# # Splitting the SSD mixer's group-norm step into a scaling step and a separate high/low split step, with new places in the schedule for the split step

A Trainium2 kernel in raw Bass, reviewed for correctness before it was run.

## The reference

~~~python
import math
import jax, jax.numpy as jnp
from jax import lax
import numpy as np
D_MODEL = 1024
BATCH = 1
SEQ = 512
DEPTH = 2
CHUNK = 64
EPS = 1e-6
HEAD_DIM = 64
A_HEADS = 8
A_KV_HEADS = 2
A_WINDOW = 128
A_WIN_CHUNKS = A_WINDOW // CHUNK
A_WIDTH = A_HEADS * HEAD_DIM
N_BUCKETS = 32
MAX_DISTANCE = 128
R_HEADS = 4
R_QK_DIM = 64
R_V_DIM = 128
R_WIDTH = R_HEADS * R_V_DIM
S_HEADS = 8
S_HEAD_DIM = 64
S_D_INNER = S_HEADS * S_HEAD_DIM
S_STATE = 64
S_GROUPS = 2
S_CONV = 4
S_XBC = S_D_INNER + 2 * S_GROUPS * S_STATE
D_MIX = A_WIDTH + R_WIDTH + S_D_INNER
IN_SPLITS = (A_HEADS * HEAD_DIM, A_KV_HEADS * HEAD_DIM, A_KV_HEADS * HEAD_DIM,
             R_HEADS * R_QK_DIM, R_HEADS * R_QK_DIM, R_WIDTH, R_WIDTH,
             S_D_INNER, S_XBC, S_HEADS)
D_IN = sum(IN_SPLITS)
FFN_DIM = 2816
FFN_CONV = 3
kernel_name = 'hybrid_swa_retention_ssd_convffn'
def rms_norm(x, g):
    xf = x.astype(jnp.float32)
    y = xf * lax.rsqrt(jnp.mean(xf * xf, axis=-1, keepdims=True) + EPS)
    return (y * g.astype(jnp.float32)).astype(x.dtype)
def causal_dwconv(x, w, b):
    K = w.shape[0]
    S = x.shape[1]
    xp = jnp.pad(x, ((0, 0), (K - 1, 0), (0, 0)))
    y = b
    for k in range(K):
        y = y + w[k] * xp[:, k:k + S]
    return y
def t5_bucket(rel):
    nb = N_BUCKETS // 2
    n = -rel
    ret = jnp.where(n < 0, nb, 0)
    n = jnp.abs(n)
    max_exact = nb // 2
    nf = jnp.maximum(n, 1).astype(jnp.float32)
    large = max_exact + (jnp.log(nf / max_exact) / math.log(MAX_DISTANCE / max_exact)
                         * (nb - max_exact)).astype(jnp.int32)
    large = jnp.minimum(large, nb - 1)
    return ret + jnp.where(n < max_exact, n, large)
def rotary(x, pos):
    half = x.shape[-1] // 2
    inv = 10000.0 ** (-jnp.arange(half, dtype=jnp.float32) / half)
    ang = pos.astype(jnp.float32)[:, None] * inv[None, :]
    cos = jnp.cos(ang)[None, :, None, :]
    sin = jnp.sin(ang)[None, :, None, :]
    xf = x.astype(jnp.float32)
    x1, x2 = xf[..., :half], xf[..., half:]
    return jnp.concatenate([x1 * cos - x2 * sin, x1 * sin + x2 * cos], axis=-1).astype(x.dtype)
def band_keys(t, nc):
    tp = jnp.pad(t, ((0, 0), (A_WIN_CHUNKS - 1, 0), (0, 0), (0, 0), (0, 0)))
    return jnp.concatenate([tp[:, i:i + nc] for i in range(A_WIN_CHUNKS)], axis=2)
def swa_sink_attention(q, k, v, sinks, attn_bias):
    Bn, S, _ = q.shape
    nc = S // CHUNK
    G = A_HEADS // A_KV_HEADS
    qc = q.reshape(Bn, nc, CHUNK, A_KV_HEADS, G, HEAD_DIM)
    kb = band_keys(k.reshape(Bn, nc, CHUNK, A_KV_HEADS, HEAD_DIM), nc)
    vb = band_keys(v.reshape(Bn, nc, CHUNK, A_KV_HEADS, HEAD_DIM), nc)
    logits = jnp.einsum('bcqhgd,bckhd->bchgqk', qc, kb).astype(jnp.float32) * (HEAD_DIM ** -0.5)
    logits = logits + attn_bias.reshape(A_KV_HEADS, G, CHUNK, A_WIN_CHUNKS * CHUNK)[None, None]
    kchunk = jnp.arange(A_WIN_CHUNKS * CHUNK) // CHUNK
    valid = (jnp.arange(nc)[:, None] + kchunk[None, :] - (A_WIN_CHUNKS - 1)) >= 0
    logits = jnp.where(valid[None, :, None, None, None, :], logits, -1e30)
    sink = jnp.broadcast_to(sinks.astype(jnp.float32).reshape(A_KV_HEADS, G)[None, None, :, :, None, None],
                            logits.shape[:-1] + (1,))
    p = jax.nn.softmax(jnp.concatenate([logits, sink], axis=-1), axis=-1)[..., :-1]
    out = jnp.einsum('bchgqk,bckhd->bcqhgd', p.astype(v.dtype), vb)
    return out.reshape(Bn, S, A_WIDTH)
def retention(q, k, v, g, gn_g):
    Bn, S, _ = q.shape
    nc = S // CHUNK
    pos = jnp.arange(S)
    q = rotary(q.reshape(Bn, S, R_HEADS, R_QK_DIM), pos)
    k = rotary(k.reshape(Bn, S, R_HEADS, R_QK_DIM), pos) * (R_QK_DIM ** -0.5)
    qc = q.reshape(Bn, nc, CHUNK, R_HEADS, R_QK_DIM)
    kc = k.reshape(Bn, nc, CHUNK, R_HEADS, R_QK_DIM)
    vc = v.reshape(Bn, nc, CHUNK, R_HEADS, R_V_DIM)
    log_gamma = jnp.log(1.0 - 2.0 ** (-5.0 - jnp.arange(R_HEADS, dtype=jnp.float32)))
    idx = jnp.arange(CHUNK, dtype=jnp.float32)
    diff = idx[:, None] - idx[None, :]
    decay_in = jnp.exp(log_gamma[:, None, None] * jnp.maximum(diff, 0.0)) * (diff >= 0)
    scores = jnp.einsum('bclhd,bcshd->bchls', qc, kc).astype(jnp.float32) * decay_in[None, None]
    y_in = jnp.einsum('bchls,bcshe->bclhe', scores, vc.astype(jnp.float32))
    k_decay = jnp.exp(log_gamma[:, None] * (CHUNK - 1 - idx)[None, :])
    kv = jnp.einsum('bcshd,bcshe->bchde', kc.astype(jnp.float32) * k_decay.T[None, None, :, :, None],
                    vc.astype(jnp.float32))
    chunk_decay = jnp.exp(log_gamma * CHUNK)[None, :, None, None]
    def step(R, kv_c):
        return chunk_decay * R + kv_c, R
    R0 = jnp.zeros((Bn, R_HEADS, R_QK_DIM, R_V_DIM), jnp.float32)
    _, R_prev = lax.scan(step, R0, jnp.moveaxis(kv, 1, 0))
    R_prev = jnp.moveaxis(R_prev, 0, 1)
    q_decay = jnp.exp(log_gamma[:, None] * (idx + 1.0)[None, :])
    y_cross = jnp.einsum('bclhd,bchde->bclhe', qc.astype(jnp.float32), R_prev) * q_decay.T[None, None, :, :, None]
    y = y_in + y_cross
    mu = jnp.mean(y, axis=-1, keepdims=True)
    var = jnp.mean(jnp.square(y - mu), axis=-1, keepdims=True)
    yn = ((y - mu) * lax.rsqrt(var + EPS)).reshape(Bn, S, R_WIDTH) * gn_g.astype(jnp.float32)
    return (jax.nn.silu(g.astype(jnp.float32)) * yn).astype(v.dtype)
def ssd_mixer(z, xbc, dt_raw, conv_w, conv_b, dt_bias, A_log, D_skip, norm_g):
    Bn, S, _ = z.shape
    nc = S // CHUNK
    HPG = S_HEADS // S_GROUPS
    xbc = jax.nn.silu(causal_dwconv(xbc, conv_w, conv_b))
    xs, Bm, Cm = jnp.split(xbc, [S_D_INNER, S_D_INNER + S_GROUPS * S_STATE], axis=-1)
    xs = xs.reshape(Bn, nc, CHUNK, S_GROUPS, HPG, S_HEAD_DIM).astype(jnp.float32)
    Bm = Bm.reshape(Bn, nc, CHUNK, S_GROUPS, S_STATE).astype(jnp.float32)
    Cm = Cm.reshape(Bn, nc, CHUNK, S_GROUPS, S_STATE).astype(jnp.float32)
    dt = jax.nn.softplus(dt_raw.astype(jnp.float32) + dt_bias.astype(jnp.float32))
    A = -jnp.exp(A_log.astype(jnp.float32))
    dt = dt.reshape(Bn, nc, CHUNK, S_GROUPS, HPG)
    a_cum = jnp.cumsum(dt * A.reshape(S_GROUPS, HPG), axis=2)
    xdt = xs * dt[..., None]
    causal = jnp.tril(jnp.ones((CHUNK, CHUNK), bool))[None, None, :, :, None, None]
    seg = a_cum[:, :, :, None] - a_cum[:, :, None, :]
    Lmat = jnp.exp(jnp.where(causal, seg, -jnp.inf))
    CB = jnp.einsum('bclgn,bcsgn->bclsg', Cm, Bm)
    y_diag = jnp.einsum('bclsgj,bcsgjp->bclgjp', CB[..., None] * Lmat, xdt)
    decay_states = jnp.exp(a_cum[:, :, -1:] - a_cum)
    states = jnp.einsum('bclgn,bclgjp->bcgjpn', Bm, xdt * decay_states[..., None])
    chunk_decay = jnp.exp(a_cum[:, :, -1])
    def step(hs, inp):
        st, dec = inp
        return dec[..., None, None] * hs + st, hs
    h0 = jnp.zeros((Bn, S_GROUPS, HPG, S_HEAD_DIM, S_STATE), jnp.float32)
    _, h_prev = lax.scan(step, h0, (jnp.moveaxis(states, 1, 0), jnp.moveaxis(chunk_decay, 1, 0)))
    h_prev = jnp.moveaxis(h_prev, 0, 1)
    y_off = jnp.einsum('bclgn,bcgjpn->bclgjp', Cm, h_prev) * jnp.exp(a_cum)[..., None]
    y = y_diag + y_off + D_skip.astype(jnp.float32).reshape(S_GROUPS, HPG)[:, :, None] * xs
    y = y.reshape(Bn, S, S_D_INNER)
    yg = (y * jax.nn.silu(z.astype(jnp.float32))).reshape(Bn, S, S_GROUPS, S_D_INNER // S_GROUPS)
    yg = yg * lax.rsqrt(jnp.mean(yg * yg, axis=-1, keepdims=True) + EPS)
    return (yg.reshape(Bn, S, S_D_INNER) * norm_g.astype(jnp.float32)).astype(z.dtype)
def conv_ffn(h, w_up, conv_w, conv_b, w_down):
    u = h @ w_up
    a, b = jnp.split(u, 2, axis=-1)
    a = causal_dwconv(a, conv_w, conv_b)
    return (jax.nn.silu(a) * b) @ w_down
def setup_inputs(seed: int = 0) -> dict:
    key = jax.random.key(seed)
    ks = jax.random.split(key, 20)
    f32 = jnp.float32
    def nrm(k, shape, s):
        return jax.random.normal(k, shape, f32) * s
    x = nrm(ks[0], (BATCH, SEQ, D_MODEL), 1.0)
    w_in = nrm(ks[1], (DEPTH, D_MODEL, D_IN), D_MODEL ** -0.5)
    w_out = nrm(ks[2], (DEPTH, D_MIX, D_MODEL), D_MIX ** -0.5)
    norm_mix_g = 1.0 + nrm(ks[3], (DEPTH, D_MODEL), 0.02)
    norm_ffn_g = 1.0 + nrm(ks[4], (DEPTH, D_MODEL), 0.02)
    final_norm_g = 1.0 + nrm(ks[5], (D_MODEL,), 0.02)
    rel_bias = nrm(ks[6], (N_BUCKETS, A_HEADS), 0.5)
    attn_sinks = nrm(ks[7], (DEPTH, A_HEADS), 0.5)
    ret_gn_g = 1.0 + nrm(ks[8], (DEPTH, R_WIDTH), 0.02)
    ssm_conv_w = nrm(ks[9], (DEPTH, S_CONV, S_XBC), S_CONV ** -0.5)
    ssm_conv_b = nrm(ks[10], (DEPTH, S_XBC), 0.01)
    dt0 = jnp.exp(jax.random.uniform(ks[11], (DEPTH, S_HEADS), f32, math.log(1e-3), math.log(1e-1)))
    ssm_dt_bias = dt0 + jnp.log(-jnp.expm1(-dt0))
    ssm_A_log = jnp.log(jax.random.uniform(ks[12], (DEPTH, S_HEADS), f32, 1.0, 16.0))
    ssm_D = 1.0 + nrm(ks[13], (DEPTH, S_HEADS), 0.1)
    ssm_norm_g = 1.0 + nrm(ks[14], (DEPTH, S_D_INNER), 0.02)
    ffn_w_up = nrm(ks[15], (DEPTH, D_MODEL, 2 * FFN_DIM), D_MODEL ** -0.5)
    ffn_conv_w = nrm(ks[16], (DEPTH, FFN_CONV, FFN_DIM), FFN_CONV ** -0.5)
    ffn_conv_b = nrm(ks[17], (DEPTH, FFN_DIM), 0.01)
    ffn_w_down = nrm(ks[18], (DEPTH, FFN_DIM, D_MODEL), FFN_DIM ** -0.5)
    return {'x': x, 'w_in': w_in, 'w_out': w_out, 'norm_mix_g': norm_mix_g,
            'norm_ffn_g': norm_ffn_g, 'final_norm_g': final_norm_g, 'rel_bias': rel_bias,
            'attn_sinks': attn_sinks, 'ret_gn_g': ret_gn_g, 'ssm_conv_w': ssm_conv_w,
            'ssm_conv_b': ssm_conv_b, 'ssm_dt_bias': ssm_dt_bias, 'ssm_A_log': ssm_A_log,
            'ssm_D': ssm_D, 'ssm_norm_g': ssm_norm_g, 'ffn_w_up': ffn_w_up,
            'ffn_conv_w': ffn_conv_w, 'ffn_conv_b': ffn_conv_b, 'ffn_w_down': ffn_w_down}
def reference(x, w_in, w_out, norm_mix_g, norm_ffn_g, final_norm_g, rel_bias, attn_sinks,
              ret_gn_g, ssm_conv_w, ssm_conv_b, ssm_dt_bias, ssm_A_log, ssm_D, ssm_norm_g,
              ffn_w_up, ffn_conv_w, ffn_conv_b, ffn_w_down):
    offs = [int(o) for o in np.cumsum(IN_SPLITS)[:-1]]
    qi = jnp.arange(CHUNK)
    kj = jnp.arange(A_WIN_CHUNKS * CHUNK)
    rel = kj[None, :] - (A_WIN_CHUNKS - 1) * CHUNK - qi[:, None]
    attn_bias = jnp.transpose(rel_bias[t5_bucket(rel)], (2, 0, 1)).astype(jnp.float32)
    for l in range(DEPTH):
        h = rms_norm(x, norm_mix_g[l])
        aq, ak, av, rq, rk, rv, rg, sz, sxbc, sdt = jnp.split(h @ w_in[l], offs, axis=-1)
        ya = swa_sink_attention(aq, ak, av, attn_sinks[l], attn_bias)
        yr = retention(rq, rk, rv, rg, ret_gn_g[l])
        ys = ssd_mixer(sz, sxbc, sdt, ssm_conv_w[l], ssm_conv_b[l], ssm_dt_bias[l],
                       ssm_A_log[l], ssm_D[l], ssm_norm_g[l])
        x = x + jnp.concatenate([ya, yr, ys], axis=-1) @ w_out[l]
        h = rms_norm(x, norm_ffn_g[l])
        x = x + conv_ffn(h, ffn_w_up[l], ffn_conv_w[l], ffn_conv_b[l], ffn_w_down[l])
    return rms_norm(x, final_norm_g)
_drawn_inputs = setup_inputs
def setup_inputs(seed=0):
    import zlib
    import numpy as np
    out = dict(_drawn_inputs(seed))
    spreads = {}
    factors = {'norm_ffn_g': 2.763,
     'final_norm_g': 19.777,
     'attn_sinks': 184.208,
     'ret_gn_g': 5.254,
     'ssm_conv_b': 5.392,
     'ssm_norm_g': 3.806,
     'ffn_conv_b': 8.0,
     'rel_bias': 2.868}
    for name, (base, spread) in spreads.items():
        noise = np.random.default_rng([zlib.crc32(name.encode()), seed]).standard_normal(out[name].shape)
        drawn = base * np.exp(spread * noise) if base else spread * noise
        out[name] = __import__('jax').numpy.asarray(drawn.astype(out[name].dtype))
    for name, factor in factors.items():
        out[name] = (out[name] * factor).astype(out[name].dtype)
    return out
~~~

## The kernel before

This version passed the check below.

Parts that the change does not touch are left out, as marked.

~~~python
import math
import concourse.bass as bass
from concourse import mybir
from contextlib import ExitStack
DEPTH = 2
D, S, P = 1024, 512, 128
KD = D // P
FFN = 2816
FT = FFN // P
HALVES = ((0, 12), (12, 10))
BLK = 128
NB = S // BLK
CH = 64
NCH = S // CH
EPS = 1e-6
NEG = -1e30
TINY = 1e-30
SLOTS = 4
POOL_SQUARES = 2
FIRST_LOADS = "x0 w0 x1 w1 x2 x3 w2 x4 x5 w3 x6 x7".split()
WARM = 6
U_CONV, U_K, U_V, U_Q, U_RK, U_RQ, U_RV = (0, 1, 2, 3, 5, 7), 4, 6, 8, 12, 14, 16
GROUP = 4
CONV_ORDER = (0, 1, 2, 5, 3, 7)
TOKEN_GROUPS = (U_RK, U_RV)
U_Z, U_RG = (20, 21, 22, 23), (24, 25, 26, 27)
N_IN = 28
U_OUT = N_IN
U_UP = [U_OUT + 24, 0]
U_DN = [U_UP[0] + 2 * HALVES[0][1], 0]
U_UP[1] = U_DN[0] + 8
U_DN[1] = U_UP[1] + 2 * HALVES[1][1]
N_UNITS = U_DN[1] + 8
N_EV = N_UNITS - 2
def unit_tiles():
    return [8] * N_IN + [4] * 24 + [8] * 24 + [12] * 8 + [8] * 20 + [10] * 8
def segments():
    units, unit_end = [None] * GROUP, [5, 6, 7, 11]
    pack_end = {0: 1, 1: 2, 2: 3, 3: 4, 4: 8, 5: 9, 6: 10, 7: 11}
    at, n = GROUP * KD, 11
    for u, tiles in enumerate(unit_tiles()[GROUP:], GROUP):
        if u in TOKEN_GROUPS:
            for k in range(SLOTS):
                pack_end[at // 4 + k] = n + 1 + k
                pack_end[at // 4 + SLOTS + k] = n + 8 + k
            units += [None] * GROUP
            unit_end += [n + 5, n + 6, n + 7, n + 11]
            at, n = at + GROUP * KD, n + 11
        if len(units) > u:
            continue
        runs, k = [], 0
        while k < tiles:
            m = min(4 - at % 4, tiles - k)
            n += 1
            runs.append((at // 4, at % 4, k, m))
            at, k = at + m, k + m
            pack_end[(at - 1) // 4] = n
        units.append(runs)
        unit_end.append(n)
    return units, unit_end, [pack_end[i] for i in range(at // 4)], n
SEGS, UNIT_END, PACK_END, N_SEGS = segments()
N_PACKS = len(PACK_END)
SEG0 = 5
SCHEDULE = (
    "G0 G1 G2 G3 H0 H1 NORM DT L0 U0 DX L1 U1 L2 L3 TT TK D4 U2 DTB D5 D6 DTC U3 CR D7 CX D8 CM BC TOL D9 SA0 D10 D11 SB0 SA1 "
    "GQ0 GQ1 GQ2 GQ3 SB1 SA2 LQ0 QE0 LQ1 QE1 LQ2 QE2 LQ3 QE3 SB2 SA3 GV0 GV1 AS0 GV2 GV3 SB3 AE0 AX0 "
    "LV0 VE0 LV1 VE1 LV2 VE2 AT0 AS1 LV3 AE1 VE3 D20 AX1 AV0 D21 ZM0 ZM1 AT1 AS2 AE2 D22 AX2 AV1 SN0 ZM2 "
    "D23 AT2 SX0 ZM3 AS3 AE3 D24 AX3 AV2 SN1 D25 SX1 D26 AT3 D27 AV3 "
    "RT0 D28 RA0 RT1 D29 RB0 RA1 RT2 D30 RQ0 RB1 RA2 RT3 D31 RQ1 RB2 RA3 D32 RQ2 RB3 D33 RQ3 D34 RN0 RM0 "
    "D35 RX0 D36 RL0 RX1 D37 RL1 D38 RX2 D39 RL2 RX3 D40 RL3 D41 D42 D43 D44 D45 D46 D47 D48 D49 D50 D51"
).split()
def step_of(name):
    head = name.rstrip("0123456789")
    return head, int(name[len(head):]) if len(name) > len(head) else 0
BANKS = {
    "NORM": (1,), "DT": (5,), "TK": (4,), "CM": (4, 5), "BC": (0, 2, 3), "SA": (0,), "SB": (1, 4, 5),
    "AS": (0, 1, 4), "AT": (2, 3), "AV": (5,), "SN": (4,),
    "RT": (0,), "RA": (1, 2), "RB": (3, 4, 5), "RN": (0, 1), "RM": (2, 3),
}
def banks_of(name):
    if name == "FNORM":
        return BANKS["NORM"]
    return BANKS[name] if name in BANKS else BANKS.get(step_of(name)[0], ())
def bank_uses():
    count, number = [0] * 6, {}
    for name in SCHEDULE + ["FNORM"]:
        head, idx = step_of(name)
        banks = banks_of(name)
        for i, b in enumerate(banks):
            if idx == NB - 1 and (head, b) in (("SB", 1), ("RB", 5)):
                continue
            number[(name, i)] = count[b]
            count[b] += 1
    return number, count
BANK_USE, BANK_TOTAL = bank_uses()
ACT_LINKS = 5
DVE_LINKS = 86
KB = 256
OFF = {}
def lay(name, at, size):
    OFF[name] = (at, at + size)
    return at + size
_a = lay("xs", 0, 8 * KB)
_a = lay("bc", _a, 4 * KB)
_a = lay("xdt", _a, 2 * KB)
_a = lay("xdec", _a, 2 * KB)
_a = lay("lm", _a, 8 * KB)
_a = lay("cs", _a, 4 * KB)
_a = lay("hst", _a, 2 * KB)
_a = lay("btok", _a, S)
_a = lay("cbm", _a, 2 * S)
_a = lay("dts", _a, S)
_a = lay("crows", _a, 2 * P)
_a = lay("aq", _a, 8 * KB)
_a = lay("ak", _a, CH + S)
_a = lay("av", _a, CH + S)
_a = lay("vwin", _a, 4 * P)
_a = lay("lg", _a, 4 * KB)
_a = lay("pt", _a, 4 * KB)
_a = lay("rk", _a, 4 * KB)
_a = lay("rq", _a, 4 * KB)
ARENA = _a
lay("relh", OFF["lg"][0], 8 + 191)
lay("relt", OFF["lg"][0] + KB, 191)
lay("vtok", OFF["xdec"][0], 8 * KB)
lay("kd", OFF["xdt"][0], KB)
lay("qd", OFF["xdt"][0] + KB, KB)
lay("qk", OFF["rk"][0], 8 * KB)
lay("qkt", OFF["cs"][0], 4 * KB)
assert OFF["qk"][1] == OFF["rq"][1]
lay("rpt", OFF["bc"][0], 2 * KB)
lay("rst", OFF["bc"][0] + 2 * KB, KB)
lay("ry", OFF["aq"][0], 8 * KB)
lay("sg", OFF["xs"][0], 8 * KB)
lay("rsq", OFF["lg"][0], 8 * KB)
assert OFF["rsq"][1] == OFF["pt"][1]
lay("fpad", 0, 2 + S)
lay("fy", 1024, S)
lay("fs", 1536, S)
lay("fb", 2048, S)
lay("fg", 2560, S)
assert OFF["vtok"][1] <= OFF["hst"][0]
def build(nc, a, out):
    f32, f32r = mybir.dt.float32, mybir.dt.float32r
    ALU, ACT, AX = mybir.AluOpType, mybir.ActivationFunctionType, mybir.AxisListType
    with ExitStack() as ctx:
        def sb(name, shape, dt=f32):
            return ctx.enter_context(nc.sbuf_tensor(name, shape, dt))
        def sem(name):
            return ctx.enter_context(nc.semaphore(name))
        x = sb("x", [P, KD, S])
        h_hi, h_lo = sb("h_hi", [P, KD, S], f32r), sb("h_lo", [P, KD, S], f32r)
# ... lines 153 to 175 left out
        scratch = nc.dram_tensor("rel_scratch", (8, 64 * 192), f32, kind="Internal").ap()
        cum_rows = nc.dram_tensor("cum_rows", (8, S), f32, kind="Internal").ap()
        exp_rows = nc.dram_tensor("exp_rows", (8, S), f32, kind="Internal").ap()
# ... lines 179 to 207 left out
        dense = [ctx.enter_context(nc.psum_tensor(f"dense{i}", [P, 512], f32)) for i in range(2)]
        M = [ctx.enter_context(nc.psum_tensor(f"mix{i}", [P, 512], f32)) for i in range(6)]
# ... lines 210 to 356 left out
        def _(act):
# ... lines 358 to 406 left out
            with act.Fori(0, DEPTH) as l:
# ... lines 408 to 424 left out
                def split_from(dst, src, done):
                    nc.scalar.activation(dst, src, ACT.Copy).then_inc(done, 1)
                for name in SCHEDULE:
                    step, n = step_of(name)
                    if step == "NORM":
                        act.wait_ge(m_ready[1], ready(name, 0, l))
                        nc.scalar.activation(rstd[:, :], M[1][:, :], ACT.Sqrt, scale=1.0 / D,
                                             bias=par["eps"][:, 0:1]).then_inc(m_free[1], 1)
                        nc.scalar.preload_act_table(ACT.Silu)
                    elif step == "G":
                        hi_to(SLOTS + n)
                    elif step in ("GQ", "GV"):
                        hi_to(2 * (U_RK if step == "GQ" else U_RV) + SLOTS + n)
                    elif step in ("LQ", "LV"):
                        if n == GROUP - 1:
                            hi_to(2 * (U_RK if step == "LQ" else U_RV) + 2 * SLOTS + n)
                    elif step == "U":
                        if n:
                            hi_to({1: 11, 2: 13, 3: 19}[n])
                        conv_silu(n)
                    elif step == "D":
                        awaited = n in U_CONV + U_Z + U_RG or n >= U_OUT + 16
                        hi_to(SEGS[n][-1][0] + 2)
                        if awaited:
                            hi_to(SEGS[n][-1][0] + SLOTS)
                        unit = l * N_EV + n + 1
                        if n in U_CONV:
                            hi_to(2 * n + 7)
                            conv_silu(n)
                        elif n in U_Z:
                            t = U_Z.index(n)
                            act.wait_ge(evac, unit)
                            zt = pad[:, n % 2, 3:3 + S]
                            nc.scalar.activation(zt, zt, ACT.Silu).then_inc(z_silu, 1)
                        elif n in U_RG:
                            t = U_RG.index(n)
                            act.wait_ge(evac, unit)
                            act.wait_ge(s_lo, l * 4 + t + 1)
                            nc.scalar.activation(sg[:, t, :], pad[:, n % 2, 3:3 + S], ACT.Silu)\
                                .then_inc(g_silu, 1)
                        elif n >= U_OUT + 16:
                            norm_tile(l * 2 + 1, n - U_OUT - 16, unit)
                    elif step == "TK":
                        act.wait_ge(dt_in, l + 1)
                        link(nc.scalar.activation(dt_e[:, :], dt_v[:, :], ACT.Abs))
                        nc.scalar.activation(exp_a[:, :], par["alog"][:, bass.ds(l * 8, 8)], ACT.Exp)
                        nc.scalar.activation(dt_e[:, :], dt_e[:, :], ACT.Exp, scale=-1.0).then_inc(dt_exp, 1)
                    elif step == "DTB":
                        act.wait_ge(dt_one, l + 1)
                        nc.scalar.activation(dt_u[:, :], dt_u[:, :], ACT.Ln).then_inc(dt_ln, 1)
                    elif step == "CR":
                        hi_to(21)
                        act.wait_ge(m_ready[5], ready("CM", 1, l))
                        nc.scalar.activation(crows[:, 0, :], M[5][:, 0:P], ACT.Copy).then_inc(rows_done, 1)
                        nc.scalar.activation(crows[:, 1, :], M[5][:, 0:P], ACT.Exp).then_inc(m_free[5], 1)
                    elif step == "TOL":
                        act.wait_ge(wdec_in, l + 1)
                        nc.scalar.activation(wdec[:, :], wdec[:, :], ACT.Exp).then_inc(wdec_exp, 1)
                        lb = lastb[:, :].rearrange("p (b h) -> p b h", h=8)
                        for g in range(2):
                            rows = slice(64 * g, 64 * g + 64)
                            nc.scalar.activation(cdec[rows, :, :], lb[rows, :, 4 * g:4 * g + 4], ACT.Exp)\
                                .then_inc(cdec_done, 1)
                    elif step == "BC":
                        act.wait_ge(m_ready[0], ready(name, 0, l))
                        nc.scalar.activation(btok, M[0][:, :], ACT.Copy).then_inc(m_free[0], 1)
                    elif step == "SA":
                        if n < 2:
                            hi_to(23 + 4 * n)
                        for g in range(2):
                            act.wait_ge(l_in, l * 8 + 2 * n + g + 1)
                            lm = lms[:, n % 2, g]
                            nc.scalar.activation(lm, lm, ACT.Exp).then_inc(l_exp, 1)
                    elif step == "ZM":
                        act.wait_ge(yg_done, l * 4 + n + 1)
                        if n >= 2:
                            act.wait_ge(m_ready[4], ready("SN0", 0, l))
                        nc.scalar.activation(sq[:, n % 2, :], xs[:, n, :], ACT.Square).then_inc(z_sq, 1)
                    elif step == "SN":
                        act.wait_ge(m_ready[4], ready(name, 0, l))
                        nc.scalar.activation(rs[:, :], M[4][:, :], ACT.Ln, scale=1.0 / 256,
                                             bias=par["eps"][:, 0:1]).then_inc(m_free[4], 1)
                        act.wait_ge(m_free[4], ready(name, 0, l) + 1)
                        nc.scalar.activation(rs[:, :], rs[:, :], ACT.Exp, scale=-0.5).then_inc(grs, 1)
                    elif step == "SX":
                        for t in (2 * n, 2 * n + 1):
                            act.wait_ge(gn_done, l * 4 + t + 1)
                            split_from(m_hi[:, t, :], xs[:, t, :], s_hi)
                    elif step == "AS":
                        act.wait_ge(m_ready[4], ready(name, 2, l))
                        nc.scalar.activation(vwin[:, n % 2, :, :], M[4][:, 0:2 * P].rearrange(
                            "p (c d) -> p c d", c=2), ACT.Copy).then_inc(m_free[4], 1)
                    elif step == "AE":
                        act.wait_ge(lg_in, l * 4 + n + 1)
                        link(nc.scalar.activation(sk[:, :], sk[:, :], ACT.Exp))
                        nc.scalar.activation(lg, lg, ACT.Exp).then_inc(lg_exp, 1)
                    elif step == "AT":
                        for c in range(2):
                            act.wait_ge(m_ready[2 + c], ready(name, c, l))
                            nc.scalar.activation(pt[:, c, :], M[2 + c][:, :], ACT.Copy).then_inc(m_free[2 + c], 1)
                    elif step == "AV":
                        b = banks_of(name)[0]
                        act.wait_ge(m_ready[b], ready(name, 0, l))
                        for c in range(2):
                            src = M[b][:, 256 * c:256 * c + 256].rearrange("p (t q) -> p t q", t=4)
                            split_from(m_hi[:, 4:8, CH * (2 * n + c):CH * (2 * n + c) + CH], src, a_hi)
                    elif step == "RT":
                        act.wait_ge(m_ready[0], ready(name, 0, l))
                        nc.scalar.activation(qkt[:, n % 2], bank(0, 4), ACT.Copy).then_inc(m_free[0], 1)
                    elif step == "RB":
                        for j in range(2):
                            act.wait_ge(m_ready[3 + j], ready(name, j, l))
                            dst = ar("ry", 2, 2)[:, :, j, BLK * n:BLK * n + BLK]
                            nc.scalar.activation(dst, M[3 + j][:, 0:2 * P].rearrange("p (t s) -> p t s", t=2),
                                                 ACT.Copy).then_inc(m_free[3 + j], 1)
                        c = slice(BLK * n, BLK * n + BLK)
                        for j in range(2):
                            act.wait_ge(m_free[3 + j], ready(name, j, l) + 1)
                        nc.scalar.activation(rsq[:, :, c], ry[:, :, c], ACT.Square).then_inc(r_sq, 1)
                        act.wait_ge(r_sq, l * NB + n + 1)
                        nc.scalar.activation(m_hi[:, 8:12, c], rsq[:, :, c], ACT.Copy).then_inc(r_sqh, 1)
                    elif step == "RM":
                        where = [("RN0", 0), ("RN0", 1), ("RM0", 0), ("RM0", 1)]
                        for t, (name, i) in enumerate(where):
                            act.wait_ge(m_ready[t], ready(name, i, l))
                            nc.scalar.activation(rs4[t], M[t][:, :], ACT.Ln, scale=1.0 / P,
                                                 bias=par["eps"][:, 0:1]).then_inc(m_free[t], 1)
                        hi_to(packs[0] + 1)
                        for t, (name, i) in enumerate(where):
                            act.wait_ge(m_free[t], ready(name, i, l) + 1)
                            nc.scalar.activation(rs4[t], rs4[t], ACT.Exp, scale=-0.5).then_inc(r_rs, 1)
                    elif step == "RX":
                        act.wait_ge(rn_done, l * 4 + n + 1)
                        split_from(m_hi[:, 8 + n, :], ry[:, n, :], r_hi)
                for half, (g0, ng) in enumerate(HALVES):
                    p0 = SEGS[U_UP[half]][0][0]
                    hi_to(p0 + 3)
                    if half == 0:
                        rms(1, "FNORM", l)
                        nc.scalar.preload_act_table(ACT.Silu)
                    e0 = UNIT_END[U_UP[half] - 1]
                    with act.Fori(0, ng) as i:
                        fi = l * FT + g0 + i
                        for s in (0, 1):
                            hi_pack(s, p0 // SLOTS + 1 + i, e0 + i * 4 + s + 1)
                        act.wait_ge(evac, l * N_EV + (U_UP[half] + 1) + i * 2)
                        nc.scalar.activation(fy, fpad[:, 2:2 + S], ACT.Identity,
                                             scale=par["fconv"][:, bass.ds(fi * 4 + 2, 1)],
                                             bias=par["fconv"][:, bass.ds(fi * 4 + 3, 1)])\
                            .then_inc(f_scaled, 1)
                        act.wait_ge(f_conv, fi + 1)
                        nc.scalar.activation(fs, fy, ACT.Silu).then_inc(f_silu, 1)
                        for s in (2, 3):
                            hi_pack(s, p0 // SLOTS + 1 + i, e0 + i * 4 + s + 1)
                        act.wait_ge(f_prod, fi + 1)
                        nc.scalar.activation(m_hi[:, bass.ds(i, 1), :], fg.unsqueeze(1), ACT.Copy)\
                            .then_inc(f_hi, 1)
                    packs[0] = p0 + 4 * ng + 4
                    for n in range(U_DN[half], U_DN[half] + 8):
                        hi_to(SEGS[n][-1][0] + 2)
                        if half == 1 and n < U_DN[1] + KD - 1:
                            norm_tile(l * 2 + 2, n - U_DN[1], l * N_EV + n + 1)
                act.wait_ge(evac, l * N_EV + (N_UNITS - 1) + 1)
                square_tile(l * 2 + 2, KD - 1)
                with act.If(l < DEPTH - 1):
                    high_tile(l * 2 + 2, KD - 1)
                    hi_to(N_PACKS + SLOTS - 1)
                assert links[0] == ACT_LINKS, links
            rms(4, "NORM", DEPTH)
        @block.vector
        def _(dve):
            V = nc.vector
# ... lines 597 to 650 left out
            with dve.Fori(0, DEPTH) as l:
# ... lines 652 to 672 left out
                for name in SCHEDULE:
# ... lines 674 to 732 left out
                                        ALU.add).then_inc(m_free[4], 1)
                        dve.wait_ge(m_free[4], ready(name, 0, l) + 1)
                        V.tensor_scalar(dt_a[:, :], dt_v[:, :], 0.0, None, ALU.max).then_inc(dt_in, 1)
                    elif step == "DTB":
                        dve.wait_ge(dt_exp, l + 1)
                        V.tensor_scalar(dt_u[:, :], dt_e[:, :], 1.0, None, ALU.add).then_inc(dt_one, 1)
                        link(V.tensor_scalar(dt_w[:, :], dt_e[:, :], 1.0, -1.0, ALU.add, ALU.add))
                        link(V.tensor_scalar(dt_w[:, :], dt_w[:, :], TINY, None, ALU.add))
                        link(V.reciprocal(dt_w[:, :], dt_w[:, :]))
                        link(V.tensor_tensor(dt_w[:, :], dt_w[:, :], dt_e[:, :], ALU.mult))
                    elif step == "DTC":
                        dve.wait_ge(dt_ln, l + 1)
                        link(V.scalar_tensor_tensor(dt_w[:, :], dt_u[:, :], TINY, dt_w[:, :], ALU.add, ALU.mult))
                        link(V.tensor_tensor(tok[:, 0:32], dt_a[:, :], dt_w[:, :], ALU.add))
                        V.scalar_tensor_tensor(dt_a[:, :].rearrange("p (b h) -> p b h", h=8),
                                               tok[:, 0:32].rearrange("p (b h) -> p b h", h=8), -1.0,
                                               exp_a[:, :].unsqueeze(1).broadcast_to([P, NB, 8]),
                                               ALU.mult, ALU.mult).then_inc(dt_done, 1)
                    elif step == "CX":
                        dve.wait_ge(m_ready[4], ready("CM", 0, l))
                        link(V.tensor_copy(tok[:, 32:64], M[4][:, 0:32]))
                        V.tensor_copy(lastb[:, :], M[4][:, 32:64]).then_inc(m_free[4], 1)
                        dve.wait_ge(m_free[4], ready("CM", 0, l) + 1)
                        V.tensor_tensor(wdec[:, :], lastb[:, :], tok[:, 32:64], ALU.subtract).then_inc(wdec_in, 1)
                    elif step == "TOL":
                        dve.wait_ge(wdec_exp, l + 1)
                        link(V.tensor_tensor(wdec[:, :], wdec[:, :], tok[:, 0:32], ALU.mult))
                        for g in range(2):
                            dve.wait_ge(m_ready[2 + g], ready("BC", 1 + g, l))
                            V.tensor_tensor(cbm[:, g], bank(2 + g, NB), consts["causal"][:, :].unsqueeze(1)
                                            .broadcast_to([P, NB, P]), ALU.mult).then_inc(m_free[2 + g], 1)
                    elif step == "SA":
                        def heads(t, at):
                            return t[:, at:at + 8].unsqueeze(2).broadcast_to([P, 8, 64])
                        dve.wait_ge(m_ready[0], ready(name, 0, l))
                        xt = bank(0, 8)
                        V.tensor_tensor(xdt.rearrange("p (h d) -> p h d", h=8), xt, heads(tok, 8 * n), ALU.mult)
                        V.tensor_tensor(xdec.rearrange("p (h d) -> p h d", h=8), xt, heads(wdec, 8 * n),
                                        ALU.mult).then_inc(m_free[0], 1)
                        dve.wait_ge(bc_loaded[n % 2], (l * 2 + n // 2 + 1) * 16)
                        for g in range(2):
                            for j in range(4):
                                at = 32 + 8 * n + 4 * g + j
                                seg = lms[:, n % 2, g, j, :]
                                ins = V.tensor_scalar(seg, seg, tok[:, at:at + 1], 0.0, ALU.subtract, ALU.min)
                            ins.then_inc(l_in, 1)
                        if n:
                            dve.wait_ge(ec_loaded[n % 2], l * (64 if n % 2 else 32) + (64 if n == 3 else 32))
                            cs = css[:, n % 2]
                            V.tensor_tensor(cs, cs, bcT[:, 1, BLK * n:BLK * n + BLK].unsqueeze(1)
                                            .broadcast_to([P, 4, P]), ALU.mult).then_inc(cs_done, 1)
                        for g in range(2):
                            dve.wait_ge(l_exp, l * 8 + 2 * n + g + 1)
                            dve.wait_ge(m_free[2 + g], ready("BC", 1 + g, l) + 1)
                            lm = lms[:, n % 2, g]
                            V.tensor_tensor(lm, lm, cbm[:, g, n, :].unsqueeze(1).broadcast_to([P, 4, P]),
                                            ALU.mult).then_inc(lm_done, 1)
                    elif step == "SB":
                        last = n == NB - 1
                        if not last:
                            dve.wait_ge(m_ready[1], ready(name, 0, l))
                            new = hst[:, (n + 1) % 2, :]
                            if n == 0:
                                V.tensor_copy(new, M[1][:, 0:256]).then_inc(m_free[1], 1)
                            else:
                                dve.wait_ge(cdec_done, l * 2 + 2)
                                link(V.tensor_tensor(new.rearrange("p (j d) -> p j d", j=4),
                                                     hst[:, n % 2, :].rearrange("p (j d) -> p j d", j=4),
                                                     cdec[:, n, :].unsqueeze(2).broadcast_to([P, 4, 64]),
                                                     ALU.mult))
                                V.tensor_tensor(new, new, M[1][:, 0:256], ALU.add).then_inc(m_free[1], 1)
                        for g in range(2):
                            dve.wait_ge(m_ready[4 + g], ready(name, 1 + g, l))
                            for j in range(2):
                                t = 2 * g + j
                                c = xs[:, t, BLK * n:BLK * n + BLK]
                                ins = V.scalar_tensor_tensor(c, c, dvec[:, bass.ds(l, 1), t],
                                                             M[4 + g][:, P * j:P * j + P], ALU.mult, ALU.add)
                                ins.then_inc(y_sum if j == 0 else m_free[4 + g], 1)
                    elif step == "SX":
                        dve.wait_ge(grs, l * 2 + n + 1)
                        for t in (2 * n, 2 * n + 1):
                            V.scalar_tensor_tensor(xs[:, t, :], xs[:, t, :], par["sng"][:, bass.ds(l * 4 + t, 1)],
                                                   rs[:, :], ALU.mult, ALU.mult).then_inc(gn_done, 1)
                        for t in (2 * n, 2 * n + 1):
                            dve.wait_ge(s_hi, l * 4 + t + 1)
                            dve.wait_ge(gn_done, l * 4 + t + 1)
                            lo_from(m_lo[:, t, :], xs[:, t, :], m_hi[:, t, :], s_lo)
                    elif step == "AS":
                        if n == 0:
                            dve.wait_ge(bias_loaded, 16 * 8)
                        else:
                            dve.wait_ge(m_ready[3], ready(f"AT{n - 1}", 1, l))
                        for g in range(2):
                            dve.wait_ge(m_ready[g], ready(name, g, l))
                            b2 = bias[:, 2 * g:2 * g + 2, :].rearrange("p m k -> p (m k)")
                            V.scalar_tensor_tensor(
                                lg[:, 512 * g:512 * g + 512].rearrange("p (c k) -> p c k", c=2),
                                bank(g, 2), 64.0 ** -0.5, b2.unsqueeze(1).broadcast_to([P, 2, 256]),
                                ALU.mult, ALU.add).then_inc(m_free[g], 1)
                        dve.wait_ge(m_free[0], ready(name, 0, l) + 1)
                        dve.wait_ge(m_free[1], ready(name, 1, l) + 1)
                        if n == 0:
                            none = lg.rearrange("p (g c m k) -> p g c m k", g=2, c=2, m=2)[:, :, 0, :, 0:CH]
                            link(V.memset(none, NEG))
                        l3 = lg.rearrange("p (r k) -> p r k", k=P)
                        link(V.tensor_reduce(mx[:, :], l3, AX.X, ALU.max))
                        snk = sinks[:, bass.ds(l, 1), :].rearrange("p o (g m) -> p (o g) m", g=2)\
                            .unsqueeze(2).broadcast_to([P, 2, 2, 2])
                        m4 = mx[:, :].rearrange("p (g c m) -> p g c m", g=2, c=2)
                        link(V.tensor_tensor(m4, m4, snk, ALU.max))
                        V.tensor_tensor(sk[:, :].rearrange("p (g c m) -> p g c m", g=2, c=2), snk, m4, ALU.subtract)
                        V.tensor_tensor(l3, l3, mx[:, :].unsqueeze(2).broadcast_to([P, 8, P]),
                                        ALU.subtract).then_inc(lg_in, 1)
                    elif step == "AX":
                        l3 = lg.rearrange("p (r k) -> p r k", k=P)
                        dve.wait_ge(lg_exp, l * 4 + n + 1)
                        link(V.tensor_reduce(den[:, :], l3, AX.X, ALU.add))
                        link(V.tensor_tensor(den[:, :], den[:, :], sk[:, :], ALU.add))
                        link(V.reciprocal(den[:, :], den[:, :]))
                        V.tensor_tensor(l3, l3, den[:, :].unsqueeze(2).broadcast_to([P, 8, P]),
                                        ALU.mult).then_inc(p_done, 1)
                    elif step == "AV":
                        av_bank = banks_of(name)[0]
                        for c in range(2):
                            dve.wait_ge(a_hi, l * 8 + 2 * n + c + 1)
                            at = CH * (2 * n + c)
                            src = M[av_bank][:, 256 * c:256 * c + 256].rearrange("p (t q) -> p t q", t=4)
                            if c == 0:
                                dve.wait_ge(a_hi, l * 8 + 2 * n + 2)
                            V.tensor_tensor(m_lo[:, 4:8, at:at + CH], src,
                                            m_hi[:, 4:8, at:at + CH].bitcast(f32), ALU.subtract)\
                                .then_inc(m_free[av_bank] if c else a_lo, 1)
                    elif step == "QE":
                        if n == 0:
                            dve.wait_ge(late_loaded, 16)
                        if n:
                            dve.wait_ge(rot_done, l * 4 + n)
                        dve.wait_ge(run_done, l * N_SEGS + (SEG0 + UNIT_END[U_RK + n]))
                        src = token_banks[n][:, :].rearrange("p (h d) -> p h d", h=8)
                        dst = qk[:, n, :].rearrange("p (h d) -> p h d", h=8)
                        tmp = rot[:, :].rearrange("p (h d) -> p h d", h=8)
                        cos, sin = (consts[c].rearrange("p (b d) -> p b d", b=NB)[:, n, :].unsqueeze(1)
                                    for c in ("cos", "sin"))
                        V.scalar_tensor_tensor(dst, src, rstdc[:, n:n + 1], cos.broadcast_to([P, 8, 64]),
                                               ALU.mult, ALU.mult)
                        V.scalar_tensor_tensor(tmp[:, :, 0:32], src[:, :, 32:64], rstdc[:, n:n + 1],
                                               sin[:, :, 0:32].broadcast_to([P, 8, 32]), ALU.mult, ALU.mult)
                        V.scalar_tensor_tensor(tmp[:, :, 32:64], src[:, :, 0:32], rstdc[:, n:n + 1],
                                               sin[:, :, 32:64].broadcast_to([P, 8, 32]),
                                               ALU.mult, ALU.mult).then_inc(evac, 1)
                        dve.wait_ge(evac, l * N_EV + U_RK + n + 1)
                        V.tensor_tensor(qk[:, n, :], qk[:, n, :], rot[:, :], ALU.add).then_inc(rot_done, 1)
                    elif step == "VE":
                        if n:
                            dve.wait_ge(evac, l * N_EV + U_RV + n)
                        dve.wait_ge(run_done, l * N_SEGS + (SEG0 + UNIT_END[U_RV + n]))
                        src = token_banks[n][:, :].rearrange("p (h d) -> p h d", h=4)
                        link(V.tensor_reduce(vmean[:, :], src, AX.X, ALU.add))
                        link(V.tensor_scalar(vmean[:, :], vmean[:, :], rstdc[:, n:n + 1], 1.0 / P, ALU.mult, ALU.mult))
                        V.scalar_tensor_tensor(vtok[:, n], src, rstdc[:, n:n + 1],
                                               vmean[:, :].unsqueeze(2).broadcast_to([P, 4, P]),
                                               ALU.mult, ALU.subtract).then_inc(evac, 1)
                    elif step == "RA":
                        dec = consts["decin"][:, :].rearrange("p (t j s) -> p t j s", t=2, j=2)
                        for j in range(2):
                            dve.wait_ge(m_ready[1 + j], ready(name, j, l))
                            V.tensor_tensor(ar("rpt", 2, 2)[:, :, j, :], M[1 + j][:, 0:256].rearrange(
                                "p (t s) -> p t s", t=2), dec[:, :, j, :], ALU.mult).then_inc(m_free[1 + j], 1)
# ... lines 902 to 983 left out
        def _(pe):
            T = nc.tensor
# ... lines 986 to 1045 left out
            with pe.Fori(0, DEPTH) as l:
# ... lines 1047 to 1128 left out
                for name in SCHEDULE:
# ... lines 1130 to 1146 left out
                    elif step == "D":
                        if n < N_IN:
                            dense_unit(n, h_src)
                        else:
# ... lines 1151 to 1153 left out
                            elif n == N_IN + 8:
                                pe.wait_ge(m_free[5], ready("AV3", 0, l) + 1)
                            dense_unit(n, m_src(4 * part), ret_tile if n == N_IN + 16 else None)
                    elif step == "NORM":
# ... lines 1158 to 1358 left out
CONSTS = {"ident": P, "ones": P, "sel": 8, "causal": P, "cos": 64 * NB, "sin": 64 * NB,
          "decin": 4 * P, "qdec": 2 * P, "kdec": 4, "gch": 2}
PARAMS = {"g": (2 * DEPTH + 1) * KD, "sconv": DEPTH * 30, "sng": DEPTH * 4, "gng": DEPTH * 4,
          "fconv": DEPTH * FT * 4, "D": DEPTH * 4, "sinks": DEPTH * 4, "dtb": DEPTH * 8, "alog": DEPTH * 8, "eps": 1}
N_CONST_LOADS = 1
G_COLS = PARAMS["g"]
EARLY = sum(CONSTS[n] for n in ("ident", "ones", "sel", "causal"))
# ... lines 1366 to 1371 left out
def constants():
# ... lines 1373 to 1380 left out
    ang = np.tile(ang.astype(np.float64), (2, 1)).reshape(64, NB, P).transpose(2, 1, 0)
# ... lines 1382 to 1441 left out
def lay_out(i):
# ... lines 1443 to 1466 left out
    for n, v in (("dtb", "ssm_dt_bias"), ("alog", "ssm_A_log")):
        p[n] = np.tile(arr(v).reshape(1, -1), (P, 1))
# ... lines 1469 to 1471 left out
def kernel(**inputs):
# ... lines 1473 to 1478 left out
    a = {n: nc.dram_tensor("in_" + n, v.shape, f32, kind="ExternalInput").ap() for n, v in arrays.items()}
    out = nc.dram_tensor("out_y", (KD, P, S), f32, kind="ExternalOutput").ap()
# ... lines 1481 to 1485 left out
~~~

## The change

The step `SX` made the Vector engine scale two tiles of `xs` by the norm, then had the Scalar engine round them into `m_hi` and the Vector engine form the remainder in `m_lo`. Each engine had to stand still for the other inside that one step. The change keeps the scaling in `SX` and moves the split into a new step `SL`, placed two or three steps later. Both engines then have other work to do while the partner's result is produced.

~~~diff
--- before.py
+++ after.py
@@ -64,9 +64,9 @@
 SCHEDULE = (
     "G0 G1 G2 G3 H0 H1 NORM DT L0 U0 DX L1 U1 L2 L3 TT TK D4 U2 DTB D5 D6 DTC U3 CR D7 CX D8 CM BC TOL D9 SA0 D10 D11 SB0 SA1 "
     "GQ0 GQ1 GQ2 GQ3 SB1 SA2 LQ0 QE0 LQ1 QE1 LQ2 QE2 LQ3 QE3 SB2 SA3 GV0 GV1 AS0 GV2 GV3 SB3 AE0 AX0 "
     "LV0 VE0 LV1 VE1 LV2 VE2 AT0 AS1 LV3 AE1 VE3 D20 AX1 AV0 D21 ZM0 ZM1 AT1 AS2 AE2 D22 AX2 AV1 SN0 ZM2 "
-    "D23 AT2 SX0 ZM3 AS3 AE3 D24 AX3 AV2 SN1 D25 SX1 D26 AT3 D27 AV3 "
+    "D23 AT2 SX0 ZM3 SL0 AS3 AE3 D24 AX3 AV2 SN1 D25 SX1 D26 AT3 SL1 D27 AV3 "
     "RT0 D28 RA0 RT1 D29 RB0 RA1 RT2 D30 RQ0 RB1 RA2 RT3 D31 RQ1 RB2 RA3 D32 RQ2 RB3 D33 RQ3 D34 RN0 RM0 "
     "D35 RX0 D36 RL0 RX1 D37 RL1 D38 RX2 D39 RL2 RX3 D40 RL3 D41 D42 D43 D44 D45 D46 D47 D48 D49 D50 D51"
 ).split()
 def step_of(name):
@@ -505,9 +505,9 @@
                         nc.scalar.activation(rs[:, :], M[4][:, :], ACT.Ln, scale=1.0 / 256,
                                              bias=par["eps"][:, 0:1]).then_inc(m_free[4], 1)
                         act.wait_ge(m_free[4], ready(name, 0, l) + 1)
                         nc.scalar.activation(rs[:, :], rs[:, :], ACT.Exp, scale=-0.5).then_inc(grs, 1)
-                    elif step == "SX":
+                    elif step == "SL":
                         for t in (2 * n, 2 * n + 1):
                             act.wait_ge(gn_done, l * 4 + t + 1)
                             split_from(m_hi[:, t, :], xs[:, t, :], s_hi)
                     elif step == "AS":
@@ -813,8 +813,9 @@
                         dve.wait_ge(grs, l * 2 + n + 1)
                         for t in (2 * n, 2 * n + 1):
                             V.scalar_tensor_tensor(xs[:, t, :], xs[:, t, :], par["sng"][:, bass.ds(l * 4 + t, 1)],
                                                    rs[:, :], ALU.mult, ALU.mult).then_inc(gn_done, 1)
+                    elif step == "SL":
                         for t in (2 * n, 2 * n + 1):
                             dve.wait_ge(s_hi, l * 4 + t + 1)
                             dve.wait_ge(gn_done, l * 4 + t + 1)
                             lo_from(m_lo[:, t, :], xs[:, t, :], m_hi[:, t, :], s_lo)
~~~

## The check

The check is the build for the chip, then a run in the instruction-level simulator with its race detector on. The run must end, and the outputs must be finite and agree with the reference within bounds. The ways it can end:

A. it passes
B. a data race: two accesses to the same memory (SBUF, PSUM or DRAM) that nothing orders, a PSUM bank conflict among them
C. a semaphore race: a wait that different increments can meet, or an increment or clear that is not ordered with a wait and can change what the wait sees
D. deadlock or hang: instructions wait on each other for ever, whether the build finds the cycle, the simulator stops, or the run times out
E. NaN or inf turns up in an output or on the way
F. wrong values: finite, but they differ from the reference by more than the check allows
G. a read of memory that was never written or still holds another tile's data, or an access out of bounds
H. the build refuses the kernel: no space, an operand or instruction that the hardware rules do not allow, or a check of the builder such as low-precision accumulation
I. the chip stops the program with an error

## The review, before the run

The Scalar, Vector and Tensor engines walk the same `SCHEDULE` list in order, so moving a step moves it in both the Scalar and the Vector stream. The risk lies in waits that rely on the old position.

**`rs` (Scalar writes in SN, Vector reads in SX).** `SN1` overwrites `rs`, which Vector reads in `SX0`. The Scalar engine used to wait on `gn_done` in `SX0`. It now does so in `SL0`, which still precedes `SN1`, and `act.wait_ge(gn_done, l * 4 + t + 1)` reaches `l*4+2` there. Safe.

**`xs` to `m_hi` to `m_lo`.** Scalar waits on `gn_done` before reading `xs`. Vector waits on `s_hi` and `gn_done` before `lo_from`. Both waits moved with their instructions. Counts stay at four per layer for `gn_done`, `s_hi` and `s_lo`. Safe.

**`ZM3` between `SX0` and `SL0`.** On Scalar it reads `xs[:, 3, :]` and writes `sq`. It needs `yg_done` and the `SN0` matmul, neither of which depends on `SL0`. Safe.

**Bank numbering and links.** `SL` has no entry in `BANKS`, so `banks_of` returns an empty tuple and `BANK_USE` is unchanged. The shown code that moved adds no `link`, so `ACT_LINKS` still holds and there is no reason for `DVE_LINKS` to change.

**`sg` over `xs`.** `lay("sg", OFF["xs"][0], 8 * KB)` puts `sg` on the same bytes as `xs`. The gate tiles `U_RG = (24, 25, 26, 27)` write `sg[:, t, :]` on Scalar in steps `D24` to `D27`. Each is guarded by `act.wait_ge(s_lo, l * 4 + t + 1)`, so that the split of `xs` tile t is finished first. The wait is needed, and it means the split of tile t must come earlier in the Scalar stream than `D(24+t)`.

For layer 0 the numbers are:

- `D24`, t = 0, needs `s_lo >= 1`. `SL0` comes before it and yields 2. Met.
- `D25`, t = 1, needs `s_lo >= 2`. Met.
- `D26`, t = 2, needs `s_lo >= 3`. The new order is `SX1 D26 AT3 SL1 D27`, so only `SL0` has run and `s_lo` is 2.
- `D27`, t = 3, needs 4. `SL1` precedes it, so its position alone would be fine.

The third increment comes from Vector in `SL1`, after `dve.wait_ge(s_hi, l * 4 + t + 1)` with t = 2, that is `s_hi >= 3`. The third `s_hi` increment comes from Scalar's `split_from(m_hi[:, 2, :], ...)` in `SL1`. In Scalar's own program that instruction lies behind `D26` and `AT3`.

The cycle is therefore: Scalar stands at `D26` for `s_lo` 3, Vector stands at `SL1` for `s_hi` 3, and `s_hi` 3 lies behind Scalar's `D26`. The visible code has no other producer of `s_lo`, and a wait of `l*4+t+1` fits exactly four increments per layer. No timing can avoid this.

In the old order `SX1` carried the split and stood before `D26`, so `s_lo` could reach 4 in time. `SL0` got a position before its first gate tile; `SL1` did not.

**Other failures first.** Before `D26` in layer 0 every moved access keeps its semaphore, so no race or wrong value is expected earlier. The read of `pad` and the write of `sg` in `D24` and `D25` are ordered as before. Numerics and shapes are untouched.

The least trustworthy place is `D26 AT3 SL1` in `SCHEDULE`, set against the `s_lo` wait in the `U_RG` branch.

Chances: A 2%, B 1%, C 1%, D 94%, E 0%, F 1%, G 0%, H 1%, I 0%.

Forecast: D

## The result

The version deadlocked.

~~~text
DeadlockException: Deadlock detected!
simulate(): machine quiescent with 23 timeline(s) still parked — deadlock:
  core 0 I-1295: parked on SemWait { wait: SyncWait { sync_type: semaphore, id: 172, ant_name: Some("ssd_lo"), wait_mode: sem_ge_reg, wait_value: None, wait_reg: Some("Activation_tmp_1151") }, receive_overhead_ns: 8 }
  core 0 I-1297: parked on DeviceAcquire { device: Engine { engine: Activation, component: WAIT_STAGE }, role: OTHER, parts: DeviceParts { mask: 65535, mode: 0 } }
  core 0 I-3266: parked on SemWait { wait: SyncWait { sync_type: semaphore, id: 171, ant_name: Some("ssd_hi"), wait_mode: sem_ge_reg, wait_value: None, wait_reg: Some("DVE_tmp_2898") }, receive_overhead_ns: 11 }
  core 0 I-5456: parked on DeviceAcquire { device: Engine { engine: PE, component: WAIT_STAGE }, role: OTHER, parts: DeviceParts { mask: 65535, mode: 0 } }
  core 0 I-5456: parked on SemWait { wait: SyncWait { sync_type: semaphore, id: 117, ant_name: Some("mix2_free"), wait_mode: sem_ge_reg, wait_value: None, wait_reg: Some("PE_tmp_5453") }, receive_overhead_ns: 29 }
  core 0 I-5457: parked on DeviceAcquire { device: Engine { engine: PE, component: WAIT_STAGE }, role: OTHER, parts: DeviceParts { mask: 65535, mode: 0 } }
  core 0 I-5459: parked on DeviceAcquire { device: Engine { engine: PE, component: WAIT_STAGE }, role: OTHER, parts: DeviceParts { mask: 65535, mode: 0 } }
  core 0 I-5460: parked on DeviceAcquire { device: Engine { engine: PE, component: WAIT_STAGE }, role: OTHER, parts: DeviceParts { mask: 65535, mode: 0 } }
  core 0 I-5463: parked on DeviceAcquire { device: Engine { engine: PE, component: WAIT_STAGE }, role: OTHER, parts: DeviceParts { mask: 65535, mode: 0 } }
  core 0 I-636: parked on SemWait { wait: SyncWait { sync_type: semaphore, id: 104, ant_name: Some("w_hi_ready"), wait_mode: sem_ge_reg, wait_value: None, wait_reg: Some("Pool_tmp_633") }, receive_overhead_ns: 35 }
  core 0 I-7167: parked on SemWait { wait: SyncWait { sync_type: semaphore, id: 105, ant_name: Some("w_lo_ready"), wait_mode: sem_ge_reg, wait_value: None, wait_reg: Some("SP_tmp_256") }, receive_overhead_ns: 0 }
  core 0 I-7195: parked on DeviceAcquire { device: Engine { engine: Pool, component: WAIT_STAGE }, role: OTHER, parts: DeviceParts { mask: 65535, mode: 0 } }
  Core 0: DVE waits for ACT, ACT waits for DVE.
  The program has branches, so an instruction said to be still to come may never run.
[cut]
~~~

## The repair

A later version passed the same check. Against the failing version:

~~~diff
--- before.py
+++ after.py
@@ -59,19 +59,19 @@
         unit_end.append(n)
     return units, unit_end, [pack_end[i] for i in range(at // 4)], n
 SEGS, UNIT_END, PACK_END, N_SEGS = segments()
 N_PACKS = len(PACK_END)
 SEG0 = 5
 SCHEDULE = (
     "G0 G1 G2 G3 H0 H1 NORM DT L0 U0 DX L1 U1 L2 L3 TT TK D4 U2 DTB D5 D6 DTC U3 CR D7 CX D8 CM BC TOL D9 SA0 D10 D11 SB0 SA1 "
     "GQ0 GQ1 GQ2 GQ3 SB1 SA2 LQ0 QE0 LQ1 QE1 LQ2 QE2 LQ3 QE3 SB2 SA3 GV0 GV1 AS0 GV2 GV3 SB3 AE0 AX0 "
     "LV0 VE0 LV1 VE1 LV2 VE2 AT0 AS1 LV3 AE1 VE3 D20 AX1 AV0 D21 ZM0 ZM1 AT1 AS2 AE2 D22 AX2 AV1 SN0 ZM2 "
-    "D23 AT2 SX0 ZM3 SL0 AS3 AE3 D24 AX3 AV2 SN1 D25 SX1 D26 AT3 SL1 D27 AV3 "
+    "D23 AT2 SX0 ZM3 SL0 AS3 AE3 D24 AX3 AV2 SN1 D25 SX1 AC3 SL1 D26 AT3 D27 AV3 "
     "RT0 D28 RA0 RT1 D29 RB0 RA1 RT2 D30 RQ0 RB1 RA2 RT3 D31 RQ1 RB2 RA3 D32 RQ2 RB3 D33 RQ3 D34 RN0 RM0 "
     "D35 RX0 D36 RL0 RX1 D37 RL1 D38 RX2 D39 RL2 RX3 D40 RL3 D41 D42 D43 D44 D45 D46 D47 D48 D49 D50 D51"
 ).split()
 def step_of(name):
     head = name.rstrip("0123456789")
     return head, int(name[len(head):]) if len(name) > len(head) else 0
 BANKS = {
     "NORM": (1,), "DT": (5,), "TK": (4,), "CM": (4, 5), "BC": (0, 2, 3), "SA": (0,), "SB": (1, 4, 5),
     "AS": (0, 1, 4), "AT": (2, 3), "AV": (5,), "SN": (4,),
@@ -512,21 +512,21 @@
                             split_from(m_hi[:, t, :], xs[:, t, :], s_hi)
                     elif step == "AS":
                         act.wait_ge(m_ready[4], ready(name, 2, l))
                         nc.scalar.activation(vwin[:, n % 2, :, :], M[4][:, 0:2 * P].rearrange(
                             "p (c d) -> p c d", c=2), ACT.Copy).then_inc(m_free[4], 1)
                     elif step == "AE":
                         act.wait_ge(lg_in, l * 4 + n + 1)
                         link(nc.scalar.activation(sk[:, :], sk[:, :], ACT.Exp))
                         nc.scalar.activation(lg, lg, ACT.Exp).then_inc(lg_exp, 1)
-                    elif step == "AT":
+                    elif step == "AC" or step == "AT" and n < NB - 1:
                         for c in range(2):
-                            act.wait_ge(m_ready[2 + c], ready(name, c, l))
+                            act.wait_ge(m_ready[2 + c], ready(f"AT{n}", c, l))
                             nc.scalar.activation(pt[:, c, :], M[2 + c][:, :], ACT.Copy).then_inc(m_free[2 + c], 1)
                     elif step == "AV":
                         b = banks_of(name)[0]
                         act.wait_ge(m_ready[b], ready(name, 0, l))
                         for c in range(2):
                             src = M[b][:, 256 * c:256 * c + 256].rearrange("p (t q) -> p t q", t=4)
                             split_from(m_hi[:, 4:8, CH * (2 * n + c):CH * (2 * n + c) + CH], src, a_hi)
                     elif step == "RT":
                         act.wait_ge(m_ready[0], ready(name, 0, l))
~~~

## Which parts matter

Each of these was run through the same check:

- only the part of the repair at lines 68 to 68 (from `"D23 AT2 SX0 ZM3 SL0 AS3 AE3 D24 AX3 AV2 SN1 D25 SX1 D26 AT3 SL1 D27 A`) of the failing version: passed the check
- only the part of the repair at lines 521 to 523 (from `elif step == "AT":`) of the failing version: deadlocked, as before

## Why

The fault is the order `SX1 D26 AT3 SL1 D27` in `SCHEDULE`, set against a wait in the Scalar engine's branch for the gate tiles. The arena lays `sg` on the same bytes as `xs` (`lay("sg", OFF["xs"][0], 8 * KB)`). A gate tile may therefore be written only after the split of the same `xs` tile is complete. The `U_RG` branch enforces this with `act.wait_ge(s_lo, l * 4 + t + 1)`, and `D26` is t = 2.

Code order on each engine around that point:

- Scalar: `D25`, `D26` (waits on `s_lo`), `AT3`, `SL1` (two `split_from` calls that increment `s_hi`).
- Vector: `SX1` (scales tiles 2 and 3, increments `gn_done`), `D26`, `AT3`, `SL1` (waits on `s_hi`, then `lo_from` increments `s_lo`).

In layer 0, `SL0` has brought both `s_hi` and `s_lo` to 2, so `D24` and `D25` pass with waits of 1 and 2. At `D26` Scalar needs `s_lo >= 3`. The holder of that increment is Vector's `SL1`, which first needs `s_hi >= 3`. The holder of that one is Scalar's own `SL1`, two steps behind the `D26` where Scalar stands. Nothing can break the cycle.

The tool's message agrees. An Activation wait is parked on `ssd_lo`, a DVE wait on `ssd_hi`, and the summary reads `DVE waits for ACT, ACT waits for DVE.` The PE wait on `mix2_free` fits as a consequence: Scalar's `AT3` branch increments `m_free[2]`, and it too lies behind `D26`. The `w_hi_ready` and `w_lo_ready` waits of Pool and SP also look like engines held up behind the stalled ones, but the lines that place them are left out.

The repair has two parts, and the runs separate them. The `SCHEDULE` line alone passed. It puts `SL1` before `D26`, so Scalar issues both splits, Vector answers with `s_lo` 3 and 4, and `D26` and `D27` find their counts. This is a cure: the wait that protects `xs` from `sg` stays, and its producer now comes first.

In that run the name `AC3` met no branch in the visible code and has no entry in `BANKS`. Scalar still copied the last transposes in `AT3`, after `D26`.

The second part moves Scalar's `AT3` copy out of `M[2]` and `M[3]` to step `AC`, which the name `AC3` in the `SCHEDULE` line places before `D26`. Applied alone it still deadlocked, since `SL1` stayed behind `D26`; without `AC3` in `SCHEDULE` it also leaves that copy with no step to run in. It has nothing to do with this fault. Moving only `SL1`, without the name `AC3`, would by the visible code be the same as the passing run; that form was not run.

Some points stay open. The waits compare against registers and the log prints no values, so the numbers 3 and 3 and layer 0 come from the code and not from the tool. The PE step that waits on `mix2_free` cannot be placed. No run shows whether the split gains any time.

## On a chip

The fault would also hang a chip: Scalar and Vector would each wait for an increment that the other can reach only after its own wait. This rests on the code, and on the Trainium skill, page "Debugging Trainium Hangs", which gives unsatisfiable semaphore waits as a usual cause of kernel hangs. No chip run is shown.

## The review in hindsight

The review was right, in both letter and cause. The deciding step was to list the four gate tiles against the count of `s_lo` that the new order can supply: "`D26`, t = 2, needs `s_lo >= 3`. The new order is `SX1 D26 AT3 SL1 D27`, so only `SL0` has run and `s_lo` is 2."

It then followed the missing increment back through Vector's wait on `s_hi` to Scalar's own `SL1`, and found it behind `D26` in Scalar's program. The log shows the same pair, `ssd_lo` on Activation and `ssd_hi` on DVE.

What led there was the shared storage of `sg` and `xs`, which explains why a gate step waits on the split at all. Its remark that the old `SX1` carried the split before `D26` also matches the cure, which is to bring `SL1` back in front of `D26`. No real flaw shows in the parts that the runs can test.

## What to carry to other kernels

When a step is split and half of it moves later in a schedule that several engines walk in order, list every wait on the semaphores which the moved half increments, in all branches. Compare the count available at each such wait in the new order with the count it asks for. Aliased buffers are a good place to look, since a wait that guards reused bytes may sit in a step with no visible tie to the one that moved. When the increment crosses to a second engine and back, trace the whole round trip: here the first link lay behind the waiter in its own program.
